# A change to a kernel

A Trainium2 kernel in Tile. Each change is traced through the code before it is run; then its result is given, and at the end why.

## The inputs

From the reference program:

~~~python
D_MODEL = 1024
BATCH = 1
SEQ = 1024
DEPTH = 2
D_INNER = 2 * D_MODEL
D_MLSTM = D_INNER // 2
D_RET = D_INNER - D_MLSTM
N_HEADS_MLSTM = 4
N_HEADS_RET = 4
HD_M = D_MLSTM // N_HEADS_MLSTM
HD_R = D_RET // N_HEADS_RET
CONV_K = 4
CHUNK = 64
EPS = 1e-6
ROPE_BASE = 10000.0
D_IN_PROJ = 5 * D_MLSTM + 2 * N_HEADS_MLSTM + 4 * D_RET
kernel_name = 'hybrid_mlstm_retention_parallel_heads'
_drawn_inputs = setup_inputs
def setup_inputs(seed: int = 0) -> dict:
    key = jax.random.key(seed)
    ks = jax.random.split(key, 16)
    f32 = jnp.float32
    x = jax.random.normal(ks[0], (BATCH, SEQ, D_MODEL), f32)
    c = jax.random.normal(ks[1], (BATCH, D_MODEL), f32)
    offset = jax.random.randint(ks[2], (BATCH, 1), 0, 4096, dtype=jnp.int32)
    positions = offset + jnp.arange(SEQ, dtype=jnp.int32)[None, :]
    w_ada = jax.random.normal(ks[3], (DEPTH, D_MODEL, 3 * D_MODEL), f32) * (0.5 * D_MODEL ** -0.5)
    b_ada = jax.random.normal(ks[4], (DEPTH, 3 * D_MODEL), f32) * 0.02
    norm_g = 1.0 + 0.02 * jax.random.normal(ks[5], (DEPTH, D_MODEL), f32)
    w_in = jax.random.normal(ks[6], (DEPTH, D_MODEL, D_IN_PROJ), f32) * (D_MODEL ** -0.5)
    conv_w = jax.random.normal(ks[7], (DEPTH, CONV_K, 2 * D_MLSTM), f32) * (CONV_K ** -0.5)
    conv_b = jax.random.normal(ks[8], (DEPTH, 2 * D_MLSTM), f32) * 0.02
    b_igate = jax.random.normal(ks[9], (DEPTH, N_HEADS_MLSTM), f32) * 0.1
    b_fgate = (jnp.linspace(3.0, 6.0, N_HEADS_MLSTM, dtype=f32)[None, :]
               + 0.1 * jax.random.normal(ks[10], (DEPTH, N_HEADS_MLSTM), f32))
    gn_m = 1.0 + 0.02 * jax.random.normal(ks[11], (DEPTH, D_MLSTM), f32)
    gn_r = 1.0 + 0.02 * jax.random.normal(ks[12], (DEPTH, D_RET), f32)
    w_out = jax.random.normal(ks[13], (DEPTH, D_INNER, D_MODEL), f32) * (D_INNER ** -0.5)
    final_g = 1.0 + 0.02 * jax.random.normal(ks[14], (D_MODEL,), f32)
    return {'x': x, 'c': c, 'positions': positions, 'w_ada': w_ada, 'b_ada': b_ada,
            'norm_g': norm_g, 'w_in': w_in, 'conv_w': conv_w, 'conv_b': conv_b,
            'b_igate': b_igate, 'b_fgate': b_fgate, 'gn_m': gn_m, 'gn_r': gn_r,
            'w_out': w_out, 'final_g': final_g}
def setup_inputs(seed=0):
    import zlib
    import numpy as np
    out = dict(_drawn_inputs(seed))
    spreads = {}
    factors = {'norm_g': 6.316,
     'conv_b': 64.0,
     'b_igate': 200.0,
     'gn_m': 22.254,
     'gn_r': 8.0,
     'final_g': 24.489}
    for name, (base, spread) in spreads.items():
        noise = np.random.default_rng([zlib.crc32(name.encode()), seed]).standard_normal(out[name].shape)
        drawn = base * np.exp(spread * noise) if base else spread * noise
        out[name] = __import__('jax').numpy.asarray(drawn.astype(out[name].dtype))
    for name, factor in factors.items():
        out[name] = (out[name] * factor).astype(out[name].dtype)
    return out
~~~

## The kernel

This version passes the check below. Parts that the changes do not touch are left out, as marked.

~~~python
import heapq
import math
from contextlib import ExitStack
from itertools import chain
import numpy as np
import concourse.bass as bass
import concourse.tile as tile
from concourse import mybir
from concourse.masks import make_identity
from concourse._compat import with_exitstack
F32 = mybir.dt.float32
F32R = mybir.dt.float32r
# ... lines 13 to 17 left out
P = 128
D = 1024
T = 1024
DEPTH = 2
HD = 256
NH = 4
KT = D // P
HALF = 512
CH = 256
NCH = T // CH
EPS = 1e-6
OFF_MQ, OFF_MK, OFF_MV, OFF_MO, OFF_MZ, OFF_I = 0, 1024, 2048, 3072, 4096, 5120
# ... lines 30 to 49 left out
        for tt in range(2):
# ... lines 51 to 62 left out
    def __init__(self, cls, shape, dt, name, nom, dram=False):
        self.cls, self.shape, self.dt, self.name, self.nom, self.dram = cls, tuple(shape), dt, name, nom, dram
# ... lines 65 to 88 left out
        free = [g for g in group if g not in sizes]
# ... lines 90 to 110 left out
    def part(self, area):
        return Ref(self.buf, self.ops, self.shape, self.dt, area)
# ... lines 113 to 123 left out
    def rearrange(self, pattern, **sizes):
        return self._more(("rearrange", (pattern,), sizes), rearranged(self.shape, pattern, sizes))
# ... lines 126 to 139 left out
    return isinstance(b, frozenset) and a in b
# ... lines 141 to 149 left out
class Program:
# ... lines 151 to 161 left out
        self.ops, self.bufs, self.classes, self.slot_width = [], [], {}, {}
# ... lines 163 to 165 left out
    def mark(self, name):
        self.marks.append((name, len(self.ops)))
# ... lines 168 to 271 left out
        after = {}
# ... lines 273 to 304 left out
    def repair(self):
        before = {}
# ... lines 307 to 314 left out
        for op in self.ops:
# ... lines 316 to 321 left out
            for _ in range(self.DEEP):
# ... lines 323 to 325 left out
                t, _, c = max(causes)
# ... lines 327 to 335 left out
    def simulate(self, queues):
        ops = self.ops
        engines = ("PE", "DVE", "ACT", "POOL", "SP")
        free = dict.fromkeys(engines, 0.0)
# ... lines 340 to 344 left out
        at = dict.fromkeys(self.STREAMS, 0)
# ... lines 346 to 406 left out
        while done < len(ops):
# ... lines 408 to 493 left out
            for o in op.succ:
                if op.bytes:
                    t1 = op.end + (0.5 if op.pin else self.FAR if op.far else self.LATE * (2 if o.eng == "PE" else 1))
                elif o.eng == op.eng:
                    t1 = op.start + op.dur if o.eng == "PE" else op.end
                else:
                    t1 = op.end + self.SYNC + (0.0 if o.eng != "PE" else self.APART if o.stream == "attn" else self.MARGIN)
# ... lines 501 to 503 left out
            for b in op.users_of:
                left[b] -= 1
                if left[b] == 0 and b.slot is not None:
# ... lines 507 to 522 left out
            self._program.other(op, wait, eng, fn, a, k)
        return op
F_TAGS = [f"F{i}" for i in range(56)]
X_TAGS = [f"X{i}" for i in range(5)]
E_TAGS = [f"E{i}" for i in range(4)]
# ... lines 528 to 533 stand in the diff
    width = {}
    for tags, n in ((F_TAGS, 512), (E_TAGS, 512), (R_TAGS, 512), (H_TAGS, 512), (C_TAGS, 512)):
        width.update(dict.fromkeys(tags, n))
    for c, n in ATT.items():
        width.update({f"{c}{i}": 512 for i in range(n)})
    width.update(zt0=1024, dm0=384, dm1=384, sd0=384, sd1=384, sl0=384)
    width.update(dict.fromkeys(X_TAGS, W_X))
    width.update({f"s{i}": 16 for i in range(10)})
    width.update({f"t{i}": 8 for i in range(8)})
    width.update(v0=516, v1=516, nd0=516, cf0=516, cf1=516)
# ... lines 544 to 550 stand in the diff
    cst = ctx.enter_context(tc.tile_pool(name="cst", bufs=1))
    wrk = ctx.enter_context(tc.tile_pool(name="wrk", bufs=1))
    dpool = ctx.enter_context(tc.tile_pool(name="dram", bufs=1, space=DRAM))
    pp = ctx.enter_context(tc.tile_pool(name="pp", bufs=1, space=PSUM))
    ctx.enter_context(tc.manual_schedule())
    prog = Program()
    prog.slot_width = slot_table()
    prog.slot_width.update({f"{c}{i}_ps": 512 for c in "pa" for i in range(4)})
    V, A, G, PE, Q = (Engine(prog, n) for n in ("DVE", "ACT", "POOL", "PE", "SP"))
    either = Either(prog)
    att = [f"{c}{i}" for c, n in ATT.items() for i in range(n)]
    classes = prog.classes
    classes.update(F=F_TAGS, X=X_TAGS, raw=R_TAGS + E_TAGS, raw2=R_TAGS + ["dm0", "dm1"], h=H_TAGS, c=C_TAGS, rt=E_TAGS, y=E_TAGS,
                   p=[f"p{i}_ps" for i in range(4)], a=[f"a{i}_ps" for i in range(4)])
    for cl, n in ATT.items():
        classes[cl] = [f"{cl}{i}" for i in range(n)]
# ... lines 567 to 572 stand in the diff
    del classes["raw2"]
    classes.update(s=[f"s{i}" for i in range(10)], s2=[f"t{i}" for i in range(8)])
    uid = [0]
    def new(cls, n, name, dt=F32, slots=None):
        uid[0] += 1
        slots = classes[cls] if slots is None else slots
        b = Buf(cls, (P, prog.slot_width[slots[0]]), dt, f"{name}_{uid[0]}", prog.nom)
        b.slots = slots
        b.shape = (P, min(prog.slot_width[s] for s in slots))
        assert n <= b.shape[1], (cls, n)
        prog.bufs.append(b)
        return Ref(b)[:, 0:n]
    def keep(name, shape, dt=F32):
        uid[0] += 1
        b = Buf(None, shape, dt, f"{name}_{uid[0]}", prog.nom)
        return Ref(b)
    def dram(name, shape):
        uid[0] += 1
        b = Buf(None, shape, F32, f"{name}_{uid[0]}", prog.nom, True)
        return Ref(b)
    def bank(cls):
        return new(cls, 512, "p" + cls)
    def f(ref):
        return ref.bitcast(F32)
    def attn(fn):
        was = prog.stream, prog.nom
        prog.stream = "attn"
        fn()
        prog.stream, prog.nom = was
    def pre(fn):
        was = prog.stream, prog.nom
        prog.stream = "pre"
        res = fn()
        prog.stream, prog.nom = was
        return res
    def mm3(o, lt, rt, start, stop, **more):
        PE.matmul(o, lt[0], rt[0], start=start, stop=False, **more)
        PE.matmul(o, lt[0], rt[1], start=False, stop=False, **more)
        PE.matmul(o, lt[1], rt[0], start=False, stop=stop, **more)
    ident = keep("ident", (P, P))
    ones = keep("ones", (P, 1))
    mhalf = keep("mhalf", (P, 4))
    rmask = keep("rmask", (P, 256))
    kc = keep("kc", (P, N_CONST))
    Q.dma_start(kc, consts)
# ... lines 618 to 620 left out
    G.affine_select(ident, rmask[:, 0:P], [[-1, P]], ALU.is_equal, 0.0, base=0, channel_multiplier=1)
    G.affine_select(rmask[:, 0:256], rmask[:, 0:256], [[1, 256]], ALU.is_ge, 0.0, base=0, channel_multiplier=-1)
    xdr = [[dram(f"xdr{i}", (4 * P, HALF)) for _ in range(2)] for i in range(2)]
    mdr = [dram(f"mdr{l}", (NH, T)) for l in range(DEPTH)]
    rdr = [[dram(f"rdr{i}{j}", (P, HALF)) for i in range(2)] for j in range(2)]
    gbdr = [dram("gbdr", (P, HALF)) for _ in range(2)]
    ndr = [[dram("ndr", (8, 32, HALF)) for _ in range(2)] for _ in range(8)]
    gdr = [[[dram("gdr", (P, HALF)) for _ in range(2)] for _ in range(2)] for _ in range(8)]
    qdr = [[dram("qdr", (2, P, T)) for _ in range(2)] for _ in range(8)]
# ... lines 630 to 640 stand in the diff
        rows = new("c", P, "rows")
        Q.dma_start(rows[0:8, :], norm_g[l].rearrange("(r c) -> r c", c=P))
        Q.dma_start(rows[8:32, :], b_ada[l].rearrange("(r c) -> r c", c=P))
        return rows
    def load_head_rows(l):
        rows = new("c", P, "rows")
        Q.dma_start(rows[0:16, :], conv_b[l].rearrange("(r c) -> r c", c=P))
        Q.dma_start(rows[16:80, :], conv_w[l].rearrange("t (r c) -> (t r) c", c=P))
        Q.dma_start(rows[80:88, :], gn_m[l].rearrange("(r c) -> r c", c=P))
        Q.dma_start(rows[88:96, :], gn_r[l].rearrange("(r c) -> r c", c=P))
        bg = cols[l][1]
        Q.dma_start(bg[0:4, :], b_fgate[l].unsqueeze(1))
        Q.dma_start(bg[32:36, :], b_igate[l].unsqueeze(1))
        return rows
    def ada_cols(l, rows, cls="a"):
        cl = cols[l][0]
        pt = bank(cls)
        PE.transpose(pt[:, 0:32], rows[0:32, :], ident[0:32, 0:32])
        V.tensor_copy(cl[:, 0:8].part("n"), pt[:, 0:8])
        V.tensor_copy(cl[:, 104:128].part("a"), pt[:, 8:32])
    def head_cols(l, rows, cls="a"):
        cl = cols[l][0]
# ... lines 663 to 669 stand in the diff
    def finish_gsh(l, k, n, psh, psc):
        cl = cols[l][0]
        V.tensor_tensor(gsh[l][:, 1, k:k + n].part(k), psh, cl[:, 104 + k:104 + k + n].part("a"), ALU.add)
        t1 = small("sm1", 4, "s2")[:, 0:n]
        V.scalar_tensor_tensor(t1, psc, 1.0, cl[:, 112 + k:112 + k + n].part("a"), ALU.add, ALU.add)
        V.tensor_tensor(gsh[l][:, 0, k:k + n].part(k), t1, cl[:, k:k + n].part("n"), ALU.mult)
    def gains(l, k, step):
        return (gsh[l][:, i, k:k + 1].part(k // step * step) for i in range(2))
    def ada_acc(acc, raws, at=0):
        for kk, raw in enumerate(raws, at):
            if kk == at:
                V.tensor_scalar(acc, raw, cact[:, kk:kk + 1], None, ALU.mult)
            else:
                V.scalar_tensor_tensor(acc, raw, cact[:, kk:kk + 1], acc, ALU.mult, ALU.add)
    def ada_rows(l, c0):
        acc = new("raw", 512, "aacc", slots=R_TAGS)
        for k in range(KT):
            raw = new("raw", 512, "araw", slots=raw_slots())
            Q.dma_start(raw, w_ada[l, k * P:(k + 1) * P, c0:c0 + 512])
            if k:
                V.scalar_tensor_tensor(acc, raw, cact[:, k:k + 1], acc, ALU.mult, ALU.add)
            else:
                V.tensor_scalar(acc, raw, cact[:, 0:1], None, ALU.mult)
            if k % 4 == 3:
                yield
        return acc
    def column_sums(pt, acc, at=0):
        for i in range(4):
            PE.matmul(pt[:, at + i:at + i + 1], acc[:, i * P:(i + 1) * P], ones, start=True, stop=True)
# ... lines 699 to 701 left out
    def ada_column_job(l, half):
        part = small("adap", 4, "s2")
        yield
        acc = yield from ada_rows(l, half * 512)
        pt = bank("p")
        column_sums(pt, acc)
        V.tensor_copy(part, pt[:, 0:4])
        yield
        acc = yield from ada_rows(l, D + half * 512)
        pt = bank("p")
        column_sums(pt, acc)
        finish_gsh(l, half * 4, 4, part, pt[:, 0:4])
    def gate_col_job(l):
        for half in range(2):
            acc = yield from ada_rows(l, 2 * D + half * 512)
            pt = bank("p")
# ... lines 718 to 723 stand in the diff
            brow = new("c", 512, "brow")
            Q.dma_start(brow[0:1, :], b_ada[l, 2 * D + half * 512:2 * D + (half + 1) * 512].unsqueeze(0))
            V.tensor_tensor(acc[0:1, :], acc[0:1, :], brow[0:1, :], ALU.add)
            pt = bank("p")
            a2 = (new("h", 512, "aH", F32R), new("h", 512, "aL", F32R))
            split_to(a2, acc)
            ones_r = new("h", P, "onesr", F32R)
            V.tensor_copy(ones_r, rmask[:, P:2 * P])
            for i in range(2):
                PE.matmul(pt, ones_r, a2[i], start=i == 0, stop=i == 1)
            g = new("c", 512, "gb")
            A.copy(g, pt)
            Q.dma_start(gbdr[half], g)
    def copy(dst, src, wait=1.0):
        either(A.copy(dst, src), (wait, "DVE", "tensor_copy", (dst, src), {}))
    def low(dst, src, high, wait=None):
        a = (dst, src, f(high), ALU.subtract)
        op = V.tensor_tensor(*a)
        if wait is not None:
            either(op, (wait, "POOL", "tensor_tensor", a, {}))
    def combine(dst, x, y, alu, wait=None):
        op = V.tensor_tensor(dst, x, y, alu)
        if wait is not None:
            either(op, (wait, "POOL", "tensor_tensor", (dst, x, y, alu), {}))
    def scaled(dst, src, scale, bias=None, wait=1.0, first="ACT"):
        func = AF.Copy if bias is None else AF.Identity
        more = {"scale": scale} if bias is None else {"scale": scale, "bias": bias}
        a = (dst, src, scale, bias, ALU.mult) if bias is None else (dst, src, scale, bias, ALU.mult, ALU.add)
        if first == "ACT":
            either(A.activation(dst, src, func, **more), (wait, "DVE", "tensor_scalar", a, {}))
        else:
            either(V.tensor_scalar(*a), (wait, "ACT", "activation", (dst, src, func), more))
# ... lines 756 to 758 left out
    def split_to(dst, src, wait=None):
        copy(dst[0], src)
        low(dst[1], src, dst[0], wait)
    def rotary_job():
        c1, c2, c3 = two_pi_split()
        for n in range(4):
            i, cs = n // 2, slice((n % 2) * CH, (n % 2 + 1) * CH)
            tiles = [new("rt", 512, "rt") for _ in range(3)]
# ... lines 767 to 772 left out
            V.tensor_tensor(a2, ang, a1, ALU.subtract)
# ... lines 774 to 776 left out
            for src, cc in ((a1, c2), (a2, c1), (a1, c1)):
                V.tensor_scalar(tmp, src, cc, None, ALU.mult)
                V.tensor_scalar(rnd, tmp, MAG_I, -MAG_I, ALU.add, ALU.add)
                V.tensor_tensor(tmp, tmp, rnd, ALU.subtract)
                V.tensor_tensor(turn, turn, tmp, ALU.add)
            for which, sh, dst in ((1, 0.0, tmp), (0, 0.25, a1)):
                if sh:
                    V.tensor_scalar(turn, turn, sh, None, ALU.add)
                V.tensor_scalar(rnd, turn, MAG_I, -MAG_I, ALU.add, ALU.add)
                V.tensor_tensor(dst, turn, rnd, ALU.subtract)
                V.tensor_scalar(dst, dst, 0.49999994, -0.49999994, ALU.min, ALU.max)
# ... lines 788 to 798 stand in the diff
        split_to(dst, src)
        return dst
    forms = {}
    def product(pt, w, form, first, last):
        for k in range(4):
            cs = slice(k * P, (k + 1) * P)
            mm3(pt, (w[0][:, cs], w[1][:, cs]), forms[form][k], first and k == 0, last and k == 3, skip_group_check=True)
    carried = [None]
    def finish_pair():
        if carried[0] is None:
            return
# ... lines 810 to 816 stand in the diff
        s1 = new("raw", 512, "s1", slots=raw_slots())
        pX, pW = bank("p"), None
        product(pX, split(a11), "B11", True, True)
        a = new("c", 512, "ca")
        copy(a, pX)
        V.tensor_tensor(s1, a21, a22, ALU.add)
        pW = bank("p")
        product(pW, split(s1), "T1", True, True)
        c = new("c", 512, "cc")
        copy(c, pW)
        finish_pair()
        V.tensor_tensor(a21, a21, a11, ALU.subtract)
        V.tensor_tensor(a11, s1, a11, ALU.subtract)
        product(pX, split(a11), "T2", False, True)
        b = new("c", 512, "cb")
        copy(b, pX)
        a12 = block(c1, 1)
        pZ = bank("p")
        product(pZ, split(a12), "B21", True, True)
        x1 = new("X", W_X, "x")
        h1 = [x1[:, lead + i * HALF:lead + (i + 1) * HALF].part(i) for i in range(2)]
        V.tensor_tensor(h1[0], pZ, a, ALU.add)
        V.tensor_tensor(a12, a12, a11, ALU.subtract)
        w4 = split(a12)
        w3 = split(a21)
        def p3():
            product(pW, w4, "B22", False, True)
            V.tensor_tensor(h1[1], pW, b, ALU.add)
            done1(x1)
        def p7():
            product(pX, w3, "T3", False, True)
            x2 = new("X", W_X, "x")
            h2 = [x2[:, lead + i * HALF:lead + (i + 1) * HALF].part(i) for i in range(2)]
            V.tensor_tensor(h2[1], pX, c, ALU.add)
            carried[0] = (pX, a22, h2, lambda: done2(x2))
        if last:
            p7()
            p3()
            finish_pair()
# ... lines 856 to 861 stand in the diff
        return OFF_MO + hg * HD + m * P
    def store_gate(hg, m, z):
        for i in range(2):
            Q.dma_start(gdr[hg][m][i], z[:, i * HALF:(i + 1) * HALF].part(i))
    def z_gate(z):
        th = new("X", T, "th")
        for i in range(2):
            cs = slice(i * HALF, (i + 1) * HALF)
            A.activation(th[:, cs].part(i), z[:, cs].part(i), AF.Tanh, scale=0.5)
        V.scalar_tensor_tensor(z, th, 1.0, z, ALU.add, ALU.mult)
    def zo_pair(hg, m):
        st = {}
        def done1(xz):
            st["z"] = xz[:, 0:T]
            z_gate(st["z"])
        def done2(xo):
            z, o = st["z"], xo[:, 0:T]
            for i in (1, 0):
                cs = slice(i * HALF, (i + 1) * HALF)
                A.activation(o[:, cs].part(i), o[:, cs].part(i), AF.Tanh, scale=0.5)
# ... lines 882 to 884 left out
    def z_pair(hg, last=False):
        def done(m):
            def go(xz):
                z = xz[:, 0:T]
# ... lines 889 to 892 left out
    def blocks_out(src, dst, dr, m, n):
        a = n // P
        V.transpose(dst[:, 0:n].rearrange("p (b a c) -> p a b c", a=a, c=32),
                    src[:, 0:n].rearrange("p (a b c) -> p a b c", a=a, c=32))
        to = dr.rearrange("(a i) q e -> i a q e", i=32)
# ... lines 898 to 907 left out
    def conv_pair(l, hg, which, after=None):
        base = (OFF_MK if which else OFF_MQ) + hg * HD
        cl = cols[l][0].part("h")
        def done(m):
            ct = which * 8 + hg * 2 + m
# ... lines 913 to 928 left out
    def rot_pair(hg, which, rot, after=None):
        base = (OFF_RK if which else OFF_RQ) + (hg % 4) * HD
        st = []
        def turn(xs, trig):
            t = new("X", T, "rx")
            for i in range(2):
                cs = slice(i * HALF, (i + 1) * HALF)
# ... lines 936 to 940 left out
        def done2(xs):
            p0, s0 = st[0]
            p1, s1 = xs[:, 0:T], turn(xs, 1)
# ... lines 944 to 954 left out
        for which in range(2):
# ... lines 956 to 961 left out
    def gate_chain(l, pgs, gt):
# ... lines 963 to 969 left out
        for half in range(2):
# ... lines 971 to 979 left out
        for half in range(2):
            A.activation(es[half][0:4], es[half][0:4], AF.Ln, bias=ones[0:4, 0:1])
        T4s = []
        for half in range(2):
# ... lines 984 to 991 left out
            lir, T4, mx = (new("gc", 512, n) for n in ("lir", "T4", "mx"))
# ... lines 993 to 1007 left out
        for half in range(2):
            T4 = T4s[half]
# ... lines 1010 to 1036 left out
    def attention(l, hg, gt):
        h, ml = hg % 4, hg < 4
        W = HD + 2 if ml else HD
        qs, ks, kts, vs, dms, sds = {}, {}, {}, {}, {}, {}
        st = {}
# ... lines 1042 to 1089 left out
        def dm_make(j):
# ... lines 1091 to 1093 left out
            src = mdr[l][h:h + 1, j * CH:(j + 1) * CH].part(j // 2)
# ... lines 1095 to 1101 left out
        def scores(j):
            raw = dms.pop(j) if ml else new("dm", 384, "sr")
# ... lines 1104 to 1131 left out
        def update(tiles):
            j, first = tiles[0] // 2, tiles[0] == 0
# ... lines 1134 to 1259 left out
    def pair_of(cls="F"):
        return new(cls, 512, "hH", F32R), new(cls, 512, "hL", F32R)
    plain = {}
    def sums_of_input(hf):
        def cut(name, srcs):
            forms[name] = []
            for s in srcs:
                two = pair_of()
# ... lines 1268 to 1286 left out
        for i, col in enumerate((zcol(0, 0), ocol(0, 0))):
# ... lines 1288 to 1292 left out
    def value_weights(l, gr, res, k2s):
        for k2 in k2s:
            raw = new("raw", 512, "vraw", slots=raw_slots())
# ... lines 1296 to 1305 left out
    def border_columns(ws, half, k, st):
        hH = plain[k, half]
        cs = slice((k % 4) * P, (k % 4 + 1) * P)
        for i, w in enumerate(ws):
# ... lines 1310 to 1312 left out
            mm3(st[i, half], (wH[:, cs], wL[:, cs]), hH, k == 0, k == KT - 1)
    def border_gate(st, half):
        z = new("F", 512, "bz")
        th = new("F", 512, "bt")
        A.activation(th, st[0, half], AF.Tanh, scale=0.5)
        V.scalar_tensor_tensor(z, th, 1.0, st[0, half], ALU.add, ALU.mult)
        A.activation(th, st[1, half], AF.Tanh, scale=0.5)
        V.scalar_tensor_tensor(z, th, 1.0, z, ALU.add, ALU.mult)
        Q.dma_start(gdr[0][0][half], z)
    def value_products(pt, vw, half, i, k):
        hH, hL = plain[k, half]
        ts = slice(i * P, (i + 1) * P)
        mm3(pt[:, 0:HD + 8], (hH[:, ts], hL[:, ts]), vw[k], k == 0, k == KT - 1)
    def border_values(vw, half, g8, pgs, banks=None):
        for i in range(4):
# ... lines 1328 to 1330 left out
            if banks is None:
                pt = bank("a")
                for k in range(KT):
                    value_products(pt, vw, half, i, k)
            else:
                pt = banks[i]
            copy(v[:, (i % 2) * HD:(i % 2 + 1) * HD].part(i % 2), pt[:, 0:HD])
# ... lines 1338 to 1341 left out
        def turn():
            pg = bank("a")
            for i in range(4):
                t = half * 4 + i
# ... lines 1346 to 1353 stand in the diff
                def product_(k, piece, i):
# ... lines 1355 to 1366 stand in the diff
                    split_to(w, raw)
                    if cc == 0:
                        hg, ct = k // 2, k % 2
                        yr, gr = new("y", 512, "yr"), new("y", 512, "yg")
                        Q.dma_start(yr, ndr[hg][half].rearrange("b j t -> (b j) t")[ct * P:(ct + 1) * P])
                        Q.dma_start(gr, gdr[hg][ct][half])
                        g4 = gr.rearrange("p (a b c) -> p a b c", a=4, c=32)
                        V.tensor_tensor(g4, yr.rearrange("p (b a c) -> p a b c", a=4, c=32), g4, ALU.mult)
                        y2 = (new("F", 512, "yH", F32R), new("F", 512, "yL", F32R))
                        gn = gn_col(l, hg, ct)
                        scaled(y2[0], gr, gn)
                        V.scalar_tensor_tensor(y2[1], gr, gn, f(y2[0]), ALU.mult, ALU.subtract)
                        yT[k] = y2
                    if k < 16 - last:
                        for i in range(4):
                            product_(k, (yT[k], w), i)
                    else:
                        pieces.append((k, (yT[k], w)))
                for i in range(4):
                    for k, piece in pieces:
                        product_(k, piece, i)
                    evac(half, cc, i, banks[i])
                after_half(half, cc)
    hf = hf_tiles()
    xss = [keep("ss", (P, 8)).rearrange("p (a b) -> p a b", a=4) for _ in range(2)]
    def row_rstd(ss):
        s, rs = small("s", 4, "s2"), small("rs", 4, "s2")
        V.tensor_tensor(s, ss[:, :, 0].part(0), ss[:, :, 1].part(1), ALU.add)
        V.tensor_scalar(s, s, 1.0 / D, EPS, ALU.mult, ALU.add)
        G.tensor_tensor(rs, s, mhalf, ALU.pow)
        return rs
    def beginning():
# ... lines 1399 to 1402 left out
        def load_x(half):
            tiles = [[new("F", 512, "x") for _ in range(2)] for _ in range(4)]
            for tt in range(4):
                row = half * 4 + tt
                for cc in range(2):
                    Q.dma_start(tiles[tt][cc], x[row * P:(row + 1) * P, cc * 512:(cc + 1) * 512])
            xts.append(tiles)
        def load_ada(g):
            raws = []
            for kk in range(KT):
                raw = new("F", 512, "araw")
                Q.dma_start(raw.rearrange("p (w c) -> p w c", w=2),
                            w_ada[0, kk * P:(kk + 1) * P].rearrange("p (w c) -> p w c", c=D)[:, 0:2, g * 256:(g + 1) * 256])
                raws.append(raw)
            return raws
        def turn_c():
            pt = bank("a")
            PE.transpose(pt[:, 0:8], crow[0:8, :], ident[0:8, 0:8])
            A.activation(cth, pt[:, 0:8], AF.Tanh, scale=0.5)
# ... lines 1422 to 1432 stand in the diff
                    square_sum(new("h", 512, "sq"), xts[half][tt][cc], xss[half][:, tt, cc:cc + 1].part(cc))
            rs = row_rstd(xss[half])
            for cc in range(2):
                for tt in range(4):
                    scaled(xts[half][tt][cc], xts[half][tt][cc], rs[:, tt:tt + 1], first="DVE")
            for k in range(KT):
                def turn():
                    pt = bank("p" if half else "a")
                    for tt in range(4):
                        PE.transpose(pt[:, tt * P:(tt + 1) * P], xts[half][tt][k // 4][:, (k % 4) * P:(k % 4 + 1) * P], ident)
                    return pt
                pt = pre(turn)
                xT[half, k] = new("F", 512, "xT")
                copy(xT[half, k], pt, 0.5)
        def ada_part(g):
            raws = load_ada(g)
            acc = new("F", 512, "aacc")
            was, prog.stream = prog.stream, "sums"
            pt = bank("p")
            for i in range(4):
                PE.matmul(pt[:, i:i + 1], raws[0][:, i * P:(i + 1) * P], cact[:, 0:1], start=i == 0, stop=False,
                          skip_group_check=True)
            ada_acc(acc, raws[1:], 1)
            for i in range(4):
                PE.matmul(pt[:, i:i + 1], acc[:, i * P:(i + 1) * P], ones, start=False, stop=i == 3,
                          skip_group_check=True)
            prog.stream = was
            finish_gsh(0, 2 * g, 2, pt[:, 0:2], pt[:, 2:4])
        def affine(half, k):
            gain, shift = gains(0, k, 2)
            two = plain[k, half] = pair_of()
            t = xT[half, k]
            scaled(two[0], t, gain, shift)
            scaled(hf_tile(hf, k, half), t, gain, shift, first="DVE")
            low(two[1], hf[k][half], two[0])
        load_x(0)
        norm_rows(0)
        pre(lambda: ada_cols(0, arows))
        ws, st, vw = [[], []], {}, []
        gr = None
        banks = None
        for g in range(4):
# ... lines 1475 to 1479 left out
            banks = banks or [bank("a") for _ in range(4)]
            for k in (2 * g, 2 * g + 1):
                affine(0, k)
                border_columns(ws, 0, k, st)
                for i in range(4):
                    value_products(banks[i], vw, 0, i, k)
        load_x(1)
        norm_rows(1)
# ... lines 1488 to 1493 stand in the diff
        at += n
    w_cur[0] = w_in[0]
    phase[0] = "border"
    prog.mark("beginning")
    prog.pin = True
    first = beginning()
    prog.pin = False
    for l in range(DEPTH):
        w_cur[0] = w_in[l]
        phase[0] = "border"
        prog.mark(f"layer {l}")
        if l:
            ws, st, vw, banks = [[], []], {}, [], None
            for h in range(2):
                border_weights(ws, h)
            value_weights(l, logit_weights(l), vw, range(KT // 2))
        else:
            ws, st, vw, banks = first
# ... lines 1512 to 1514 left out
        for half in range(2):
            if l or half:
                for k in range(KT):
                    border_columns(ws, half, k, st)
            border_gate(st, half)
            border_values(vw, half, g8, pgs, banks if half == 0 else None)
# ... lines 1521 to 1525 left out
        attn(lambda: gate_chain(l, pgs, gt))
        phase[0] = "ml"
        jobs = []
        if l == 0:
# ... lines 1530 to 1535 stand in the diff
            def start_attention(hg=hg):
                attn(lambda: attention(l, hg, gt))
            if hg == 4:
                todo.append(("rot", None))
# ... lines 1540 to 1551 left out
            elif hg < 6:
# ... lines 1553 to 1557 left out
        for kind, go in todo:
# ... lines 1559 to 1563 left out
            n += 1
            for at, job in jobs:
                if n >= at:
                    next(job, None)
# ... lines 1568 to 1573 stand in the diff
            sq = {}
            def evac(half, cc, i, pt):
# ... lines 1576 to 1581 stand in the diff
                    A.activation(sq[half], xr, AF.Square)
                else:
                    o = new("F", 512, "o")
                    A.activation(o, xr, AF.Square)
                    V.tensor_tensor(sq[half], sq[half], o, ALU.add)
                z = new("F", 512, "z")
                V.transpose(z.rearrange("p (b c) -> p b c", c=32), xr.rearrange("p (b c) -> p b c", c=32))
                Q.dma_start(xdr[half][cc][i * P:(i + 1) * P, :].part(i), z)
            def norm(half):
                pt = bank("p")
                for i in range(4):
                    PE.matmul(pt[:, i:i + 1], sq[half][:, i * P:(i + 1) * P], ones, start=True, stop=True)
                s, rs = small("s", 4, "s2"), small("rs", 4, "s2")
                V.tensor_scalar(s, pt[:, 0:4], 1.0 / D, EPS, ALU.mult, ALU.add)
                G.tensor_tensor(rs, s, mhalf, ALU.pow)
                dg = new("F", 512, "dg")
                V.tensor_tensor(dg.rearrange("p (a b) -> p a b", a=4), ident.unsqueeze(1).to_broadcast([P, 4, P]),
                                rs.unsqueeze(2).to_broadcast([P, 4, P]), ALU.mult)
                pr = bank("p")
                PE.matmul(pr, rmask[:, P:2 * P], dg, start=True, stop=True)
                for k in range(KT):
                    gain, shift = gains(1, k, 4)
                    xn = nhf[k][half]
                    two = plain[k, half] = pair_of()
                    V.tensor_tensor(xn, xn, pr, ALU.mult)
                    A.activation(two[0], xn, AF.Identity, scale=gain, bias=shift)
                    A.activation(xn, xn, AF.Identity, scale=gain, bias=shift)
                    V.tensor_tensor(two[1], xn, f(two[0]), ALU.subtract)
            later = []
            def after_half(half, cc):
                if (half, cc) == (1, 0):
                    pre(lambda: norm(0))
                if (half, cc) == (1, 1):
                    pre(lambda: norm(1))
            output(l, evac, after_half, {(1, 1): 2})
            hf = nhf
        else:
            gb, fg = [], []
            for i in range(2):
                t = new("F", 512, "gb")
                Q.dma_start(t, gbdr[i])
                gb.append(t)
                t = new("F", 512, "fg")
                Q.dma_start(t, final_g[i * 512:(i + 1) * 512].unsqueeze(0).to_broadcast([P, 512]))
                V.tensor_scalar(t, t, math.sqrt(D), None, ALU.mult)
                fg.append(t)
            rows_ = {}
            def residual(half, cc, tt):
                xr = new("F", 512, "xr")
# ... lines 1631 to 1636 stand in the diff
                xr = rows_[tt, cc] = residual(half, cc, tt)
                tmp = new("c", 512, "tmp")
                V.tensor_tensor(tmp, pt, gb[cc], ALU.mult)
                V.tensor_tensor(xr, xr, tmp, ALU.add)
                A.activation(tmp, xr, AF.Square, accum_out=xss[half][:, tt, cc:cc + 1].part((tt, cc)))
                if cc == 0:
                    V.tensor_tensor(xr, xr, fg[0], ALU.mult)
                    return
                s, rs = small("s", 1, "s2"), small("rs", 1, "s2")
                V.tensor_scalar(s, xss[half][:, tt, 0:1].part((tt, 0)), xss[half][:, tt, 1:2].part((tt, 1)), EPS * D,
                                ALU.add, ALU.add)
                G.tensor_tensor(rs, s, mhalf[:, 0:1], ALU.pow)
                x0 = rows_[tt, 0]
                A.activation(x0, x0, AF.Copy, scale=rs)
                Q.dma_start(out[row * P:(row + 1) * P, 0:512], x0)
                V.scalar_tensor_tensor(xr, xr, rs, fg[1], ALU.mult, ALU.mult)
                Q.dma_start(out[row * P:(row + 1) * P, 512:1024], xr)
            output(l, evac, lambda half, cc: None, {(1, 1): 4})
    for cl in ("hx", "hu", "vw", "gc", "rt", "y"):
        assert all(t in prog.slot_width for t in classes[cl])
    made = prog.order(ROUNDS)
    if REPORT:
        REPORT(prog, made)
    engines = {"DVE": nc.vector, "ACT": nc.scalar, "POOL": nc.gpsimd, "PE": nc.tensor, "SP": nc.sync}
    def real(v):
        if not isinstance(v, Ref):
            return v
        b = v.buf
        if b.real is None:
            if b.dram:
                b.real = dpool.tile(list(b.shape), b.dt, name=b.name)
            elif b.slot is None:
                b.real = cst.tile(list(b.shape), b.dt, tag=b.name, name=b.name)
            elif b.slot.endswith("_ps"):
                b.real = pp.tile([P, 512], b.dt, tag=b.slot, bufs=1, name=b.name)
            else:
                b.real = wrk.tile([P, prog.slot_width[b.slot]], b.dt, tag=b.slot, bufs=1, name=b.name)
        return v.resolve()
    for op in made:
        getattr(engines[op.eng], op.fn)(*[real(v) for v in op.a], **{n: real(v) for n, v in op.k.items()})
# ... lines 1677 to 1683 stand in the diff
    import concourse.bacc as _bacc
    from concourse.bass_utils import run_bass_kernel_spmd as _run
    nc = _bacc.Bacc("TRN2", target_bir_lowering=False, num_devices=1, dynamic_dma_scratch_size=1024)
    arrays, args = {}, []
# ... lines 1688 to 1693 stand in the diff
        arrays[f"in_{name}_dram"] = a
        args.append(nc.dram_tensor(f"in_{name}_dram", a.shape, mybir.dt.from_np(a.dtype), kind="ExternalInput").ap())
    a = shape_constants()
    arrays["in_consts_dram"] = a
    args.append(nc.dram_tensor("in_consts_dram", a.shape, mybir.dt.from_np(a.dtype), kind="ExternalInput").ap())
    for i, (shape, dtype) in enumerate(_OUTS):
# ... lines 1700 to 1706 left out
~~~

## The check

Each version is built for the chip and then run in the instruction-level simulator with its race detector on. The run must end, and the outputs must be finite and agree with the reference within bounds. A version can fail by a data race, a semaphore race, a deadlock, NaN or inf, wrong values, a read of memory that it has not written, or a refusal by the build. The simulator fills memory that was never written with NaN and refuses most reads of bytes that still belong to an earlier tile. Tile gives a tile its slot at its first write; tiles of one tag take their slots in the order in which the code first writes them, while other ready work may be reordered; a deadlock over slots is found when the kernel is built.

## Change 1, to the kernel above

~~~diff
--- before.py
+++ after.py
@@ -528,6 +528,7 @@
 R_TAGS = [f"R{i}" for i in range(6)]
 H_TAGS = [f"H{i}" for i in range(9)]
 C_TAGS = [f"C{i}" for i in range(3)]
+FORMS = ("B11", "T1", "T2", "B22", "B21", "T3", "T4")
 ATT = {"q": 2, "kk": 2, "kt": 2, "st": 4}
 W_X = 1028
 def slot_table():
@@ -544,7 +545,7 @@
     return width
 @with_exitstack
 def tile_hybrid_trunk(ctx, tc, x, xt, c, positions, w_ada, b_ada, norm_g, w_in, w_gate, conv_w, conv_b,
-                      b_igate, b_fgate, gn_m, gn_r, w_out, final_g, consts, out):
+                      b_igate, b_fgate, gn_m, gn_r, w_out, w_out_b, final_g, consts, out):
     nc = tc.nc
     x = x[0]
     out = out[0]
@@ -567,6 +568,7 @@
     classes.update(zt=["zt0"], dm=["dm0", "dm1"], sd=["sd0", "sd1"], sl=["sl0"], v=["v0", "v1"], nd=["nd0"],
                    cf=["cf0", "cf1"])
     classes["hx"] = X_TAGS
+    classes["oc"] = C_TAGS + X_TAGS
     classes["hu"] = [t for t in att if t[:2] != "st"]
     classes["vw"] = ["st0", "st1", "st2", "st3", "v0", "v1", "nd0", "sd0", "sd1", "dm0", "dm1", "cf0", "cf1", "zt0"] + E_TAGS[1:]
     classes["gc"] = att + ["v0", "v1", "nd0", "cf0", "cf1"]
@@ -630,11 +632,15 @@
     kdr = [dram("kdr", (P, 8, 192)) for _ in range(8)]
     vdr = [dram("vdr", (P, 8, 256)) for _ in range(8)]
     v0dr = [dram("v0dr", (P, 512)) for _ in range(4)]
+    ydr = dram("ydr", (D, T))
+    fdr = {n: [dram("fdr", (P, HALF)) for _ in range(4)] for n in ("T1", "T2", "T3", "T4")}
+    odr = [[dram("odr", (P, HALF)) for _ in range(2)] for _ in range(KT)]
     gsh = [keep(f"gsh{l}", (P, 2, KT)) for l in range(DEPTH)]
     cols = [[keep(f"cols{l}", (P, P)), keep(f"bg{l}", (P, 1))] for l in range(DEPTH)]
     cact = keep("cact", (P, KT))
     cth = keep("cth", (P, KT))
     gcol = keep("gcol", (P, KT))
+    ngcol = keep("ngcol", (P, KT))
     def small(name, n, cls="s"):
         return new(cls, n, name)
     def load_ada_rows(l):
@@ -663,7 +669,8 @@
         pt = bank(cls)
         PE.transpose(pt[:, 0:96], rows[0:96, :], ident[0:96, 0:96])
         V.tensor_copy(cl[:, 8:88].part("h"), pt[:, 0:80])
-        V.tensor_scalar(cl[:, 88:96].part("g"), pt[:, 80:88], 0.25, None, ALU.mult)
+        V.tensor_scalar(cl[:, 88:92].part("g"), pt[:, 80:84], 0.25, None, ALU.mult)
+        V.tensor_scalar(cl[:, 92:96].part("g"), pt[:, 84:88], -0.25, None, ALU.mult)
         V.tensor_scalar(cl[:, 96:104].part("g"), pt[:, 88:96], 0.5, None, ALU.mult)
     def gn_col(l, hg, ct):
         return cols[l][0][:, 88 + 2 * hg + ct:89 + 2 * hg + ct].part("g")
@@ -718,6 +725,8 @@
             column_sums(pt, acc)
             V.tensor_tensor(gcol[:, 4 * half:4 * half + 4].part(half), pt[:, 0:4],
                             cols[l][0][:, 120 + 4 * half:124 + 4 * half].part("a"), ALU.add)
+            V.tensor_scalar(ngcol[:, 4 * half:4 * half + 4].part(half), gcol[:, 4 * half:4 * half + 4].part(half), -1.0,
+                            None, ALU.mult)
     def gate_row_job(l):
         for half in range(2):
             acc = yield from ada_rows(l, 2 * D + half * 512)
@@ -788,11 +797,16 @@
                 Q.dma_start(rdr[which][i][:, cs].part(n % 2), dst)
             yield
     def halves(col, h):
-        return w_cur[0][(col if col < OFF_I else col - 8) // P, h]
+        src = w_cur[0]
+        if isinstance(src, Ref):
+            src = src.part(frozenset((k, i) for k in range(4 * h, 4 * h + 4) for i in range(2)))
+            return src[h * HALF:(h + 1) * HALF, col:col + P].rearrange("(a p) b -> p a b", p=P)
+        return src[(col if col < OFF_I else col - 8) // P, h]
     w_cur = [None]
     def block(col, h):
         raw = new("raw", 512, "raw", slots=raw_slots())
-        Q.dma_start(raw, halves(col, h))
+        src = halves(col, h)
+        Q.dma_start(raw.rearrange("p (a b) -> p a b", a=4) if isinstance(src, Ref) else raw, src)
         return raw
     def split(src):
         dst = (new("h", 512, "wH", F32R), new("h", 512, "wL", F32R))
@@ -810,7 +824,8 @@
         pX, a22, x2, done = carried[0]
         carried[0] = None
         product(pX, split(a22), "T4", False, True)
-        copy(x2[0], pX)
+        if x2 is not None:
+            copy(x2[0], pX)
         done()
     def pair(c1, c2, lead, done1, done2, last=False):
         a11, a21, a22 = block(c1, 0), block(c2, 0), block(c2, 1)
@@ -856,6 +871,64 @@
         else:
             p3()
             p7()
+    def two_out(l, pairs):
+        st = [{} for _ in pairs]
+        def gain(i, sign):
+            return gcol[:, i:i + 1].part(i // 4) if sign > 0 else ngcol[:, i:i + 1].part(i // 4)
+        def keep_(s, name, bank_, i, sign):
+            t = s[name] = new("oc", 512, "o" + name)
+            if l == 0:
+                scaled(t, bank_, gain(i, sign))
+            else:
+                copy(t, bank_)
+        def out(i, half, t):
+            Q.dma_start(odr[i][half], t)
+        def add(s, name, bank_, i, half, sign):
+            t = s[name]
+            if l == 0:
+                V.scalar_tensor_tensor(t, bank_, gain(i, sign), t, ALU.mult, ALU.add)
+            elif sign > 0:
+                V.tensor_tensor(t, bank_, t, ALU.add)
+            else:
+                V.scalar_tensor_tensor(t, bank_, -1.0, t, ALU.mult, ALU.subtract if name == "b" else ALU.add)
+            out(i, half, t)
+        for s, (i1, i2) in zip(st, pairs):
+            s["a11"] = block(i1 * P, 0)
+            s["X"] = bank("p")
+            product(s["X"], split(s["a11"]), "B11", True, True)
+            keep_(s, "a", s["X"], i1, 1)
+        for s, (i1, i2) in zip(st, pairs):
+            s["a21"], a22 = block(i2 * P, 0), block(i2 * P, 1)
+            V.tensor_tensor(a22, s["a21"], a22, ALU.add)
+            s["s1"] = a22
+            s["W"] = bank("p")
+            product(s["W"], split(a22), "T1", True, True)
+            keep_(s, "c", s["W"], i2, 1)
+            V.tensor_tensor(s["a21"], s["a21"], s["a11"], ALU.add)
+            V.tensor_tensor(s["a11"], a22, s["a11"], ALU.add)
+        for s, (i1, i2) in zip(st, pairs):
+            product(s["X"], split(s["a11"]), "T2", False, True)
+            keep_(s, "b", s["X"], i1, -1)
+        for s, (i1, i2) in zip(st, pairs):
+            a12 = block(i1 * P, 1)
+            V.tensor_tensor(a12, a12, s["a11"], ALU.add)
+            product(s["W"], split(a12), "B22", False, True)
+            add(s, "b", s["W"], i1, 1, -1)
+        for s, (i1, i2) in zip(st, pairs):
+            s["Z"] = bank("p")
+            product(s["Z"], split(block(i1 * P, 1)), "B21", True, True)
+            add(s, "a", s["Z"], i1, 0, -1)
+        for s, (i1, i2) in zip(st, pairs):
+            product(s["X"], split(s["a21"]), "T3", False, True)
+            add(s, "c", s["X"], i2, 1, 1)
+        for s, (i1, i2) in zip(st, pairs):
+            product(s["X"], split(block(i2 * P, 1)), "T4", False, True)
+            d = new("oc", 512, "od")
+            if l == 0:
+                scaled(d, s["X"], gain(i2, -1))
+            else:
+                scaled(d, s["X"], -1.0)
+            out(i2, 0, d)
     def zcol(hg, m):
         return (OFF_MZ if hg < 4 else OFF_RZ) + (hg % 4) * HD + m * P
     def ocol(hg, m):
@@ -1346,8 +1419,64 @@
                 PE.transpose(pg[0:36, i * P:(i + 1) * P], g8[:, 36 * t:36 * t + 36], ident)
             pgs.append(pg)
         attn(turn)
+    def y_piece(l, hg, ct, i):
+        k = 2 * hg + ct
+        both = new("X", T, "yg")
+        yr, g = (both[:, j * HALF:(j + 1) * HALF].part(j) for j in range(2))
+        Q.dma_start(yr, ndr[hg][i].rearrange("b j t -> (b j) t")[ct * P:(ct + 1) * P])
+        Q.dma_start(g, gdr[hg][ct][i])
+        g4 = g.rearrange("p (a b c) -> p a b c", a=4, c=32)
+        V.scalar_tensor_tensor(g4, yr.rearrange("p (b a c) -> p a b c", a=4, c=32), gn_col(l, hg, ct), g4, ALU.mult, ALU.mult)
+        Q.dma_start(ydr[k * P:(k + 1) * P, i * HALF:(i + 1) * HALF].part((k, i)), g)
+    def y_job(l):
+        steps = chain()
+        for k in range(4):
+            for hg in (k // 2, k // 2 + 2):
+                for i in range(2):
+                    y_piece(l, hg, k % 2, i)
+                    next(steps, None)
+                    yield
+            if l == 0:
+                steps = form_steps(l, k)
+        yield from steps
+    def form_source(l, k, half):
+        rows, cs = slice(k * P, (k + 1) * P), slice(half * HALF, (half + 1) * HALF)
+        return w_out[l, rows, cs] if l else ydr[rows, cs].part((k, half))
+    def form_steps(l, k):
+        for chain_ in ((("B11", 0, 0), ("T1", 0, 1), ("T2", 1, 1), ("T4", 1, 0)), (("B22", 1, 1), ("T3", 0, 1))):
+            t = new("h", 512, "fx")
+            for n, (name, kh, half) in enumerate(chain_):
+                src = form_source(l, k + 4 * kh, half)
+                if n:
+                    G.dma_start(t, src, accum_op=ALU.add)
+                    Q.dma_start(fdr[name][k], t)
+                    yield
+                else:
+                    Q.dma_start(t, src)
+    PLAIN = {"B11": (0, 0), "B21": (1, 0), "B22": (1, 1)}
+    def resident_forms(l):
+        forms.clear()
+        for name in FORMS:
+            forms[name] = []
+            for k in range(4):
+                t, two = new("y", 512, "yf"), pair_of()
+                if name in PLAIN:
+                    Q.dma_start(t, form_source(l, k + 4 * PLAIN[name][0], PLAIN[name][1]))
+                else:
+                    Q.dma_start(t, fdr[name][k])
+                if name == "T2":
+                    scaled(two[0], t, -1.0)
+                    V.scalar_tensor_tensor(two[1], t, -1.0, f(two[0]), ALU.mult, ALU.subtract)
+                else:
+                    split_to(two, t)
+                forms[name].append(two)
+    def first_half(l):
+        resident_forms(l)
+        w_cur[0] = ydr if l else w_out_b
+        for i in (0, 2):
+            two_out(l, ((i, 4 + i), (i + 1, 5 + i)))
     def output(l, evac, after_half, alone):
-        yT = [None] * 16
+        yT = {}
         for half in range(2):
             for cc in range(2):
                 banks = [bank("a" if cc else "p") for _ in range(4)]
@@ -1355,12 +1484,12 @@
                     y, w = piece
                     s = slice(i * P, (i + 1) * P)
                     if l == 0:
-                        mm3(banks[i], (w[0][:, s], w[1][:, s]), y, k == 0, k == 15)
+                        mm3(banks[i], (w[0][:, s], w[1][:, s]), y, k == 8, k == 15)
                     else:
-                        mm3(banks[i], (y[0][:, s], y[1][:, s]), w, k == 0, k == 15)
+                        mm3(banks[i], (y[0][:, s], y[1][:, s]), w, k == 8, k == 15)
                 pieces = []
                 last = alone.get((half, cc), 0)
-                for k in range(16):
+                for k in range(8, 16):
                     raw = new("raw", 512, "wo", slots=R_TAGS)
                     Q.dma_start(raw, w_out[l, k * P:(k + 1) * P, cc * 512:(cc + 1) * 512])
                     w = (new("h", 512, "oH", F32R), new("h", 512, "oL", F32R))
@@ -1422,11 +1551,6 @@
             V.scalar_tensor_tensor(cact, cth, 1.0, pt[:, 0:8], ALU.add, ALU.mult)
             V.tensor_scalar(cact, cact, 0.5, None, ALU.mult)
         pre(turn_c)
-        def spin():
-            pt = bank("p")
-            for _ in range(60):
-                PE.transpose(pt[:, 0:P], ident, ident)
-        pre(spin)
         def norm_rows(half):
             for tt in range(4):
                 for cc in range(2):
@@ -1488,6 +1612,11 @@
         for k in range(KT):
             affine(1, k)
         return ws, st, vw, banks
+    def by_two(job):
+        for _ in job:
+            if next(job, 0) == 0:
+                return
+            yield
     gbuf, gt, at = keep("gbuf", (P, 288)), {}, 0
     for name, n in (("COL", 128), ("ME", 32), ("eul", 32), ("em", 32), ("wd", 64)):
         gt[name] = gbuf[:, at:at + n].part(name)
@@ -1530,6 +1659,9 @@
             jobs += [(2, rotary_job()), (5, chain(ada_column_job(1, 0), ada_column_job(1, 1), gate_col_job(0)))]
         else:
             jobs += [(7, gate_row_job(1))]
+        jobs.append((14, y_job(l)))
+        if l:
+            jobs.append((4, chain(*[form_steps(l, k) for k in range(4)])))
         todo = []
         for hg in range(8):
             ml = hg < 4
@@ -1568,6 +1700,8 @@
         for at, job in jobs:
             for _ in job:
                 pass
+        prog.mark(f"first half {l}")
+        first_half(l)
         prog.mark(f"output {l}")
         nhf = hf_tiles() if l == 0 else None
         if l == 0:
@@ -1576,6 +1710,7 @@
                 ct = cc * 4 + i
                 xr = hf_tile(nhf, ct, half)
                 Q.dma_start(xr, xt[ct * P:(ct + 1) * P, half * HALF:(half + 1) * HALF])
+                G.dma_start(xr, odr[ct][half], accum_op=ALU.add)
                 V.scalar_tensor_tensor(xr, pt, gcol[:, ct:ct + 1].part(ct // 4), xr, ALU.mult, ALU.add)
                 if ct == 0:
                     sq[half] = new("F", 512, "sqs")
@@ -1631,6 +1766,10 @@
                 src = xdr[half][cc].rearrange("(g i) (b j) -> b i g j", i=32, j=32)
                 for b in range(4):
                     Q.dma_start(xr[b * 32:(b + 1) * 32, :].rearrange("i (g j) -> i g j", j=32).part(b), src[4 * tt + b])
+                part = new("y", 512, "part")
+                Q.dma_start(part, odr[half * 4 + tt][cc])
+                V.tensor_tensor(part, part, gb[cc], ALU.mult)
+                V.tensor_tensor(xr, xr, part, ALU.add)
                 return xr
             def evac(half, cc, tt, pt):
                 row = half * 4 + tt
@@ -1677,7 +1816,7 @@
 ROUNDS = 8
 REPORT = None
 _INS = ['x', 'xt', 'c', 'positions', 'w_ada', 'b_ada', 'norm_g', 'w_in', 'w_gate', 'conv_w', 'conv_b', 'b_igate', 'b_fgate',
-        'gn_m', 'gn_r', 'w_out', 'final_g']
+        'gn_m', 'gn_r', 'w_out', 'w_out_b', 'final_g']
 _OUTS = [((1, T, D), 'float32')]
 def kernel(**inputs):
     import numpy as _np
@@ -1688,6 +1827,7 @@
     w = inputs['w_in']
     tiles = _np.concatenate([w[:, :, :OFF_I], w[:, :, OFF_I + 8:]], axis=2).reshape(DEPTH, 2, 4, P, -1, P)
     inputs = dict(inputs, w_in=tiles.transpose(0, 4, 1, 3, 2, 5).reshape(DEPTH, -1, 2, P, 4 * P),
+                  w_out_b=inputs['w_out'][0, :D].reshape(2, 4, P, -1, P).transpose(3, 0, 2, 1, 4).reshape(-1, 2, P, 4 * P),
                   w_gate=w[:, :, OFF_I:OFF_I + 8].reshape(DEPTH, KT, P, 8).transpose(0, 2, 1, 3).reshape(DEPTH, P, -1), xt=inputs['x'][0].T)
     for name in _INS:
         a = _np.ascontiguousarray(inputs[name])
~~~

### Trace

1. Hunks in order.
- `FORMS` names seven forms; the new argument `w_out_b` enters `_INS` and `kernel`.
- Class `"oc"` = 3 C tags and 5 X tags.
- New DRAM `ydr`, `fdr`, `odr`; new `ngcol`.
- `head_cols`: columns 92:96 of `cl` get -0.25.
- `gate_col_job` writes `ngcol = -gcol`.
- `halves` and `block` accept a DRAM `Ref`; `finish_pair` tolerates `x2 is None`.
- `two_out`: seven products per pair, banks `"p"`, results to `odr`.
- `y_piece`, `y_job`, `form_steps`, `resident_forms`, `first_half`: gated y to `ydr`, accumulating DMAs into `"h"` tiles.
- `output` runs k = 8..15, with start at `k == 8`.
- `spin` removed; `by_two` added, with no printed caller.
- Jobs `(14, y_job(l))` and, for l = 1, the `form_steps` chain; `first_half(l)` precedes `output`.
- The `evac` of layer 0 and `residual` of layer 1 add `odr`.

2. Signs. `gn_col(l, hg, ct)` reads column `88 + 2*hg + ct`. Columns 92:96 are hg = 2, 3, that is k = 4..7. So `ydr` rows 512:1024 hold the negated y. `output` now reads k = 8..15 only, hg = 4..7, columns 96:104, which keep 0.5. The negation therefore reaches `y_piece` alone among the printed readers.

3. Forms, stored values. Let F11, F12 be rows 0:512 (halves 0, 1) and F21, F22 rows 512:1024. The first chain loads F11, then adds (0,1), (1,1), (1,0): T1 = F11+F12, T2 = T1+F22, T4 = T2+F21. The second loads F22 and adds (0,1): T3 = F22+F12. `resident_forms` negates T2 (`scaled(two[0], t, -1.0)`, low part `-t - high`), so T2' = -(F11+F12+F22). PLAIN gives B11 = F11, B21 = F21, B22 = F22.

4. Algebra of `two_out`, stored values. `block(c, h)` gives a11 = (i1,0), a12 = (i1,1), a21 = (i2,0), a22 = (i2,1).
- X1 = a11 F11, kept as a.
- W1 = (a21+a22)(F11+F12), kept as c.
- `s["a21"]` becomes a21+a11; `s["a11"]` becomes S = a21+a22+a11.
- X2 = X1 - S(F11+F12+F22), kept as b.
- W2 = W1 + (a12+S)F22.
- Out (i1,1) = -(X2+W2). For l = 0, `keep_` scales by `ngcol` and `add` by `ngcol`. For l = 1, `-1.0*W - t` with `ALU.subtract`. Expanding: X2+W2 = a11F11 + (a21+a22)(F11+F12) - S(F11+F12) + a12F22 = -a11F12 + a12F22. The output is a11F12 - a12F22.
- Out (i1,0) = a - Z = a11F11 - a12F21.
- X3 = X2 + (a21+a11)(F22+F12) = -(a21+a22)F11 - a22F12 - a22F22. Out (i2,1) = X3+W1 = a21F12 - a22F22.
- X4 = X3 + a22(F11+F12+F22+F21) = -a21F11 + a22F21. Out (i2,0) = -X4.
Every output has the form (kh=0 term) minus (kh=1 term). For l = 0 the forms come from `ydr`, so F2x is negated. For l = 1 the weights come from `ydr`, so a12 and a22 are negated. In both layers the minus cancels and the true sum results.

5. Indices. Pairs are (0,4), (1,5), then (2,6), (3,7), so `odr[0..7][0..1]` are all written. For l = 0, `halves` returns `w_out_b[i, h]`; the host layout is (block, h, p, a, b) with row h*512 + a*128 + p, matching `product`'s slice k against `ydr` row block k + 4h. `odr[i]` is column block i and half is the token half, read as `odr[ct][half]`, already gained by `gcol`; `evac` then adds `pt*gcol`. For l = 1, `halves` takes `ydr` rows `h*HALF:(h+1)*HALF`, tokens `col:col+P`, so i is a token block and half a column half. `residual` reads `odr[half*4+tt][cc]` and multiplies by `gb[cc]`. Both agree.

6. Who writes before the reads? `y_job`: trip k = 0 writes pieces 0 and 4 (hg 0 and 2, ct 0); k = 1 pieces 1, 5; k = 2 (hg 1, 3) pieces 2, 6; k = 3 pieces 3, 7. `form_steps(0, k)` is created after trip k and needs rows k and k+4, both halves, already written. It has 4 yields against 4 `next(steps, None)` calls in the next trip; the fourth call writes T3, and `yield from steps` finishes k = 3. All 16 `fdr` tiles are written before `first_half`. `ngcol` is written in `gate_col_job(0)`, drained by the job loop before `first_half(0)`. Does `y_job` at n >= 14 read `ndr[2]` and `ndr[3]` after `attention` has written them? The second step pair needs hg = 2 at about n = 16, and hg = 3 from about n = 24. The lines that build `todo` and start the attentions are left out.

7. Part labels. `ydr` is written under `(k, i)` and read under `(k, half)` or a frozenset of such pairs; the printed line `isinstance(b, frozenset) and a in b` treats a member as overlapping its set. `gcol` and `ngcol` are written under `half` and read under `i // 4`, the same values 0 and 1. `both` parts 0 and 1 are disjoint halves.

8. Accumulating DMA. The Trainium skill page "DMA: Bandwidth & Descriptors" requires accumulation to be issued from GpSimd, and warns that it needs the earlier DMA's completion first. All three uses are `G.dma_start`. In `form_steps` the order on `t` is load, accumulate, store to `fdr`, accumulate; each touches the whole tile, so Tile places completion waits between them. In `evac`, `xr` is loaded, accumulated, then read by VectorE, each time through the same view, all of `xr`. Source and destination are both F32, so no cast arises. These are the first printed GpSimd DMAs, and the build sets `dynamic_dma_scratch_size=1024`; the Trainium skill gives 16 KiB as the usual carveout and does not say what a 128-partition, 2 KiB-row transfer needs of a smaller one. This stays open.

9. PSUM. `two_out` holds X0, X1, W0, W1 on four `"p"` banks. W is last read by `add(s, "b", ...)`, before `s["Z"] = bank("p")`, so Z takes a freed W bank while X stays. Continuation with `first` False adds onto bits set by the bank's own start; each bank holds one group. ScalarE and VectorE read one PSUM input each.

10. Slots. Forms take 7 x 4 x 2 = 56 F tiles, exactly `F_TAGS`; each is released after its last product, and in code order those products come before `output` allocates the F tiles of `yT`. `"oc"` peaks at a, c, b for two pairs, 6 of 8. In code order raw tiles peak at both a11, both a21 and one a22, 5; each a22 dies in its own trip of step two, so a12 fits, though `raw_slots()` is left out. `"h"` holds one `fx` beside splits, within 9. Growth in SBUF is `ngcol`, 32 bytes per partition. Removing `spin` drops only transposes into an unread bank.

11. Weighing. No fault follows from the printed lines: algebra, indices and slot counts close. The riskiest new access is the accumulate onto `fx`, closed by whole-tile dependencies and by `yield from steps`. Open risks are the software DMA under the 1024-byte scratch and the timing of `y_job` against `ndr`. The forecast is a pass.

Verdict before the run: it passes the check (chance of passing: 62 in 100).

### Result

The version was refused by the build.

~~~text
AssertionError: scalar_tensor_tensor: in0 lowers to [[1028, 128], [32, 4], [128, 4], [1, 32]], which has 3 free dimensions of more than one element; the compiler back end takes at most two besides the partition dimension (contiguous dimensions merge: slice or rearrange the operand so that they do, or issue one scalar_tensor_tensor per outer index) (the compiler back end: "ScalarTensorTensor instruction requires 2D or 3D inputs")
  line 1843, in kernel: tile_hybrid_trunk(tc, *args)
  line 1815, in tile_hybrid_trunk: getattr(engines[op.eng], op.fn)(*[real(v) for v in op.a], **{n: real(v) for n, v in op.k.items()})
~~~

## Trying a fix

The build refuses in0 of a `scalar_tensor_tensor`. Its access pattern has partition step 1028 (`W_X`) and count 128, then free pairs [32, 4], [128, 4], [1, 32]. Those belong to `yr.rearrange("p (b a c) -> p a b c", a=4, c=32)` in `y_piece`: a steps 32, b steps 128, c steps 1, and 512 / (4 * 32) gives b its count of 4. No neighbouring pair merges, so three free dimensions remain where this instruction takes two. The change fused the gain into that multiply; `output` keeps the same permuted view in a `tensor_tensor`, which the passing kernel already uses. The repair must apply product and gain without a permuted operand in `scalar_tensor_tensor`. A `tensor_tensor` followed by a flat `tensor_scalar` does so in two instructions, against four for one per outer index. The other added `scalar_tensor_tensor` calls use flat operands.

~~~diff
--- before.py
+++ after.py
@@ -1427,5 +1427,6 @@
         Q.dma_start(g, gdr[hg][ct][i])
         g4 = g.rearrange("p (a b c) -> p a b c", a=4, c=32)
-        V.scalar_tensor_tensor(g4, yr.rearrange("p (b a c) -> p a b c", a=4, c=32), gn_col(l, hg, ct), g4, ALU.mult, ALU.mult)
+        V.tensor_tensor(g4, yr.rearrange("p (b a c) -> p a b c", a=4, c=32), g4, ALU.mult)
+        V.tensor_scalar(g, g, gn_col(l, hg, ct), None, ALU.mult)
         Q.dma_start(ydr[k * P:(k + 1) * P, i * HALF:(i + 1) * HALF].part((k, i)), g)
     def y_job(l):
~~~

The permuted view now enters only `tensor_tensor`, a form that passed in `output`, and the gain acts on a flat 512-column view in place. The values change by rounding order alone, and no tile is added. The 16 calls of `y_piece` per layer add 16 VectorE instructions, which may shift the schedule. Faults behind the refusal remain possible: the accumulating DMAs with scratch 1024, the time of `y_job` against `ndr`, or slots. A pass is somewhat more likely than not. Chance of passing: 66 in 100.

The patched version passed the check.

The run confirms that splitting the multiply ends the refusal and that the whole version passes, in the simulator and not on a chip. The patch cures the fault: product and gain both remain, `ydr` keeps its meaning, and only the rounding order changes. It gives up the fusion, at one more VectorE instruction per piece. The printed code shows no second place to mend.

## Why change 1 failed

The deciding rule is the build's own, stated in its message: `scalar_tensor_tensor` takes at most two free dimensions of more than one element besides the partition, counted after contiguous ones merge. Before the change the choice of instruction kept this view legal: in `output` it fed `V.tensor_tensor(g4, ...)`, and the gain `gn` was applied afterwards to the flat `gr`.

On a chip. The build refuses this version, so no program exists and nothing reaches a chip.

The trace in hindsight. No step checked the operands of the new instruction in `y_piece`. Step 1 reduced it to "gated y to `ydr`", step 2 looked only at its sign, and step 7 only at labels: "`both` parts 0 and 1 are disjoint halves". The printed code pointed at it: `output` puts the same permuted view into `V.tensor_tensor`, and the printed `scalar_tensor_tensor` calls of the passing kernel take flat operands. Step 11's "No fault follows from the printed lines" was therefore false.

Step 6's counts hold: hg 0 is served at n = 14 and 15, hg 2 first at n = 16, and hg 3 first at n = 24 after hg 1 at 22. Step 8's "All three uses are `G.dma_start`" miscounts: the diff prints two accumulating DMAs, one in `form_steps` and one in the `evac` of layer 0, while `residual` adds `odr` on VectorE. This error did not bear on the result. The code behind the open risks of steps 6 and 8 is unchanged in the patched version, so neither risk fails the check.

To carry over. When a change gives a `scalar_tensor_tensor` a permuted view, for instance by fusing a scalar multiply into a `tensor_tensor`, write out each operand's steps and counts and merge what is contiguous: `scalar_tensor_tensor` takes at most two free dimensions of more than one element, even where `tensor_tensor` accepted the same view with three.
